# A change to a kernel

A Trainium2 kernel in raw Bass. Each change is traced through the code before it is run; then its result is given, and at the end why.

## The inputs

From the reference program:

~~~python
D_MODEL = 1024
BATCH = 1
SEQ = 512
DEPTH = 2
CHUNK = 64
Q_BLOCK = 128
ROPE_THETA = 10000.0
EPS = 1e-6
NEG_INF = -1e30
A_HEADS = 8
A_KV_HEADS = 2
A_HEAD_DIM = 64
A_WINDOW = 128
A_WIN_CHUNKS = A_WINDOW // CHUNK
MLA_HEADS = 8
MLA_Q_RANK = 256
MLA_KV_RANK = 128
MLA_NOPE = 64
MLA_ROPE = 32
MLA_V = 64
FOX_HEADS = 8
FOX_HEAD_DIM = 64
N_BRANCH = 3
BRANCH_WIDTH = 512
P_HEADS = 8
P_NKEYS = 128
P_EXPERTS = P_NKEYS * P_NKEYS
P_DKEY = 128
P_HALF = P_DKEY // 2
P_TOPK = 16
P_TOKEN_BLOCK = 128
IN_SIZES = (A_HEADS * A_HEAD_DIM, A_KV_HEADS * A_HEAD_DIM, A_KV_HEADS * A_HEAD_DIM,
            MLA_Q_RANK, MLA_KV_RANK, MLA_ROPE,
            FOX_HEADS * FOX_HEAD_DIM, FOX_HEADS * FOX_HEAD_DIM, FOX_HEADS * FOX_HEAD_DIM, FOX_HEADS,
            N_BRANCH * D_MODEL)
IN_COLS = sum(IN_SIZES)
kernel_name = "hybrid_chunk_causal_swa_mla_fox_peer"
~~~

The reference program's inputs, by name, type and shape:

~~~text
x: float32 [1, 512, 1024]
c: float32 [1, 1024]
w_ada: float32 [2, 1024, 6144]
b_ada: float32 [2, 6144]
norm1_g: float32 [2, 1024]
norm2_g: float32 [2, 1024]
w_in: float32 [2, 1024, 5800]
b_gate: float32 [2, 3072]
b_forget: float32 [2, 8]
swa_sink: float32 [2, 8]
swa_qnorm: float32 [2, 64]
swa_knorm: float32 [2, 64]
mla_q_norm: float32 [2, 256]
mla_w_q_up: float32 [2, 256, 768]
mla_kv_norm: float32 [2, 128]
mla_w_kv_up: float32 [2, 128, 1024]
mla_qnorm: float32 [2, 96]
mla_knorm: float32 [2, 96]
fox_qnorm: float32 [2, 64]
fox_knorm: float32 [2, 64]
w_branch: float32 [2, 3, 512, 1024]
w_out: float32 [2, 1024, 1024]
peer_w_q: float32 [2, 1024, 1024]
peer_sub_keys: float32 [2, 2, 128, 64]
peer_u: float32 [2, 16384, 1024]
peer_v: float32 [2, 16384, 1024]
~~~

## The kernel

This version passes the check below. Parts that the changes do not touch are left out, as marked.

~~~python
from contextlib import ExitStack
import numpy as np
import concourse.bass as bass
from concourse import mybir
F32 = mybir.dt.float32
F32R = mybir.dt.float32r
BF16 = mybir.dt.bfloat16
U32 = mybir.dt.uint32
ALU = mybir.AluOpType
ACT = mybir.ActivationFunctionType
AX = mybir.AxisListType
ds = bass.ds
LAYERS = 2
D = 1024
T = 512
KT = D // 128
TT = T // 128
HEADS = 8
PAIRS = HEADS // 2
# ... lines 20 to 24 left out
GROUP = 4
TOKENS = 32
# ... lines 27 to 29 left out
TILES = {
# ... lines 31 to 43 left out
STEPS = {"ada": 6, "norm1": 1, "swa_kv": 1, "swa": PAIRS, "mla_c": 1, "mla": PAIRS, "fox": PAIRS,
# ... lines 45 to 64 left out
class Signal:
    def __init__(self, sem, per_step, credit=1):
        self.sem = sem
        self.per_step = per_step
        self.credit = credit
        self.base, n = {}, credit
        for stage in STAGES:
            self.base[stage] = n
            n += STEPS[stage] * per_step.get(stage, 0)
        self.per_layer = n - credit
    def at(self, stage, layer, step, n):
        return layer * self.per_layer + step * self.per_step.get(stage, 0) + (self.base[stage] + n)
# ... lines 77 to 100 left out
def build_trunk(nc, x_t, stream, vecs, consts, tab_u, tab_v, out_t, route_dram, stages=None, layers=LAYERS):
    stages = stages or STAGES
    ctx = ExitStack()
    with ctx:
        def sb(name, shape, dt=F32):
            return ctx.enter_context(nc.sbuf_tensor(name, shape, dt))
        def sem(name):
            return ctx.enter_context(nc.semaphore(name))
        signals = []
        def signal(name, per_step, credit=1):
            signals.append(Signal(sem(name), per_step, credit))
            return signals[-1]
        C = sb("C", [128, CONST_COLS])
        V = sb("V", [128, VEC_COLS])
# ... lines 115 to 129 stand in the diff
            a = arena[:, at[0]:at[0] + cols]
            at[0] += cols
            if dt != F32:
                a = a.bitcast(dt)
            if len(shape) == 1:
# ... lines 135 to 138 left out
        oT = [carve(4 * T, [4, T]) for _ in range(3)]
# ... lines 140 to 149 left out
        probs = carve(2 * T, [2, T])
        pnorm = carve(2 * T, [2, T])
        probsT = carve(2 * T, [2, T])
        stat = carve(64, [64])
        fgt = carve(4 * T, [4, T])
# ... lines 155 to 160 stand in the diff
        q_peer = carve(2 * T, [2, T])
        sval_cur = carve(2 * TT * 2 * 16, [2, TT, 2, 16])
        sidx_cur = carve(2 * TT * 2 * 16, [2, TT, 2, 16], U32)
        rest = carve(8 * 128, [8, 128])
# ... lines 165 to 174 left out
        pickT = carve(3 * T, [3, T])
        keep = at[0]
        route = [carve(128 * TOKENS, [128, TOKENS]) for _ in range(2)]
        oh_i = carve(2 * 4 * 128, [2, 4, 128])
# ... lines 179 to 189 stand in the diff
        def cst(name):
            a, w = CONST[name]
            return C[:, a:a + w]
        def vec(name):
# ... lines 194 to 198 left out
        setup_done = sem("setup_done")
        vecs_loaded = sem("vecs_loaded")
        cond_sigmoid = sem("cond_sigmoid")
        cond_ready = sem("cond_ready")
# ... lines 203 to 209 stand in the diff
        mod_columns = signal("mod_columns", {"ada": 1})
        mod_drained = signal("mod_drained", {"ada": 1})
        squares = signal("squares", {"norm1": KT, "norm2": KT})
        square_sums = signal("square_sums", {"norm1": KT, "norm2": KT})
# ... lines 214 to 248 left out
        Q = 2 * TOKENS // 4
        onehots = signal("onehots", {"route": Q})
        route_product = signal("route_product", {"route": Q})
        route_copied = signal("route_copied", {"route": Q})
        route_stored = [signal(f"route_stored{b}", {"route": 16}, credit=0) for b in range(2)]
        route_free = [signal(f"route_free{b}", {"route": 1}) for b in range(2)]
        route_loaded = signal("route_loaded", {"dense": 16}, credit=0)
# ... lines 256 to 270 stand in the diff
            return [s for s in STAGES if s in stages_]
        nstage = len(stages)
        def enter(eng, stage, layer):
            eng.wait_ge(boundary, (layer * nstage + stages.index(stage)) * 4 + 1)
# ... lines 275 to 277 left out
        def tile(stage, layer, step, n):
            slots = TILES[stage][1]
            slot, turn = slots[n], slots[:n + 1].count(slots[n])
            loaded = tile_loaded[slot]
            return W[:, slot, :], loaded.sem, loaded.at(stage, layer, step, 16 * turn)
        def earlier(signal, stage, layer, step, n, depth):
            return signal.at(stage, layer, step, max(n - depth + 1, 0))
        def proj_wait(eng, stage, layer, step, n):
            if stage == "mla" and n < 4:
                eng.wait_ge(proj_ready.sem, proj_ready.at(stage, layer, step, n + 1))
            elif stage == "mla_c" and n == 3:
                eng.wait_ge(proj_ready.sem, proj_ready.at(stage, layer, step, 1))
            else:
                t = {"mla": 0, "mla_c": min(n, 3)}.get(stage, n)
                eng.wait_ge(tile_used.sem, tile_used.at(stage, layer, step, t + 1))
# ... lines 293 to 313 left out
        block = ctx.enter_context(nc.Block())
        @block.sync
        def _(sp):
            sp.dma_start(C[:], consts).then_inc(consts_loaded, 16)
            sp.dma_start(xT[:], x_t).then_inc(x_loaded, 16)
            with sp.Fori(0, layers) as layer:
                sp.dma_start(V[:], vecs[layer]).then_inc(vecs_loaded, 16)
                tenant = {}
                count = 0
                for stage in [s for s in stages if s in TILES]:
                    steps, slots = TILES[stage]
                    before = [tenant[s] for s in slots if s in tenant]
                    if before:
                        sp.wait_ge(tile_used.sem, layer * tile_used.per_layer + (max(before) + 1))
                        sp.sem_inc(held, 1)
                    with sp.Fori(0, steps) as step:
# ... lines 330 to 336 stand in the diff
                                src = tab[layer * KEYS + step * GROUP + n % GROUP]
# ... lines 338 to 344 stand in the diff
            sp.dma_start(out_t, xT[:]).then_inc(out_stored, 16)
            sp.wait_ge(out_stored, 16)
        @block.tensor
        def _(pe):
            mm = nc.tensor.matmul
            def product3(out, w, a, first, last):
                mm(out, w[0], a[0], start=first, stop=False)
                mm(out, w[0], a[1], start=False, stop=False)
                return mm(out, w[1], a[0], start=False, stop=last)
            def load_wait(stage, layer, step, n):
                w, loaded, value = tile(stage, layer, step, n)
                pe.wait_ge(loaded, value)
                return w
            def project(out, w, act, width=128, off=0, pitch=128, kts=KT):
                for k in range(kts):
                    last = mm(out, w[:, k * pitch + off:k * pitch + off + width], act[:, k, :],
                              start=(k == 0), stop=(k == kts - 1))
                return last
# ... lines 363 to 369 left out
            def proj_bank(stage, layer, step, n):
                pe.wait_ge(proj_drained.sem, earlier(proj_drained, stage, layer, step, n, 2))
                return P0[n % 2]
            def norm_sums(stage, layer, step, u):
                tiles_, parts, _, _, _, ones, rot = norms(stage)[u]
                first = sum(len(x[0]) for x in norms(stage)[:u])
                for i, n in enumerate(tiles_):
# ... lines 377 to 379 left out
                    elif i == 0:
                        pe.wait_ge(proj_rstd.sem, proj_rstd.at(stage, layer, step, u))
                    last = mm(NS[0:parts, :], ones[0:parts, 0:parts], sq[0:parts, (first + i) % 2, :],
                              start=(i == 0), stop=(i == len(tiles_) - 1))
                last.then_inc(proj_sums.sem, 1)
            def norm_rotate(stage, layer, step, u):
                tiles_, parts, _, _, _, _, rot = norms(stage)[u]
# ... lines 387 to 389 left out
            def values(stage, layer, step, n, w, act, off, pitch, kts, src=0):
                bank = proj_bank(stage, layer, step, n)
                for t in range(TT):
                    for k in range(kts):
                        last = mm(bank[:, t * 128:(t + 1) * 128], act[:, src + k, t * 128:(t + 1) * 128],
                                  w[:, k * pitch + off:k * pitch + off + 128], start=(k == 0), stop=(k == kts - 1))
                last.then_inc(tile_used.sem, 1)
            def attention(stage, layer, step):
# ... lines 398 to 400 left out
                def scores(u):
                    e, i = units[u]
                    rows, q, k = head(stage, e)
                    tiles_ = key_tiles(stage, i)
                    width = len(tiles_) * 128
                    pe.wait_ge(probs_ready.sem, earlier(probs_ready, stage, layer, step, u, 2))
                    if stage == "fox" and i == 0:
                        pe.wait_ge(forget_bias.sem, forget_bias.at(stage, layer, step, e + 1))
                    masked = width if stage == "swa" else 128
                    for lo, hi in ((0, width - masked), (width - masked, width)):
                        if lo == hi:
                            continue
                        out = S0[u % 2][:, lo:hi]
                        plain = hi < width
                        last = mm(out, q[rows, i * 128:(i + 1) * 128],
                                  k[rows, tiles_[0] * 128 + lo:tiles_[0] * 128 + hi],
                                  start=True, stop=plain and stage != "fox")
                        if stage == "fox":
                            bias_rows = slice(64 * e, 64 * e + 40)
                            last = mm(out, fq_head[bias_rows, e, i * 128:(i + 1) * 128], cst("fk")[bias_rows, lo:hi],
                                      start=False, stop=plain)
                    mlo = m0 + (256 - width if stage == "swa" else 0)
                    mm(out, ident16[:], masks16[:, mlo:mlo + masked], start=False, stop=True
                       ).then_inc(scores_ready.sem, 1)
                def turn(u):
# ... lines 426 to 428 left out
                    pe.wait_ge(turned_copied.sem, earlier(turned_copied, stage, layer, step, u, 2))
                    for b in range(n):
                        last = nc.tensor.transpose(T0[u % 2][:, b * 128:(b + 1) * 128],
                                                   pnorm[:, u % 2, b * 128:(b + 1) * 128], cst("ident"))
                    last.then_inc(probs_turned.sem, 1)
                def output(u):
# ... lines 435 to 439 left out
                    for b, kt in enumerate(tiles_):
                        last = mm(O0[64 * e:64 * e + 64, i * 128:(i + 1) * 128], v_cur[:, kt, 64 * e:64 * e + 64],
                                  probsT[:, u % 2, b * 128:(b + 1) * 128], start=(b == 0), stop=(b == len(tiles_) - 1))
                    last.then_inc(unit_out.sem, 1)
# ... lines 444 to 452 left out
            with pe.Fori(0, layers) as layer:
                if "ada" in stages:
# ... lines 455 to 457 left out
                    with pe.Fori(0, STEPS["ada"]) as step:
                        for k in range(KT):
# ... lines 460 to 462 left out
                            for h in range(2):
                                last = mm(PS[h][0:1, :], cond[:, 1, k:k + 1], w[:, h * 512:(h + 1) * 512],
# ... lines 465 to 468 left out
                        for k in range(KT):
                            last = mm(PS[2][:, k:k + 1], row[0:1, k * 128:(k + 1) * 128], cst("one")[0:1, :],
# ... lines 471 to 533 left out
                if "fox" in stages:
                    enter(pe, "fox", layer)
                    with pe.Fori(0, PAIRS) as step:
                        for n in range(2):
                            w = load_wait("fox", layer, step, n)
                            project(proj_bank("fox", layer, step, n)[:], w, hT).then_inc(tile_used.sem, 1)
# ... lines 540 to 546 left out
                if "gates" in stages:
                    enter(pe, "gates", layer)
                    with pe.Fori(0, 4) as step:
                        tile_of = [0, 1, 3, 4, 6, 7]
                        wb = {}
                        for g in range(6):
                            i = g % 3
                            w = load_wait("gates", layer, step, tile_of[g])
                            pe.wait_ge(branch_gated.sem, earlier(branch_gated, "gates", layer, step, g, 2))
                            project(PS[g % 2][:], w, hT).then_inc(tile_used.sem, 1)
                            if g % 2 == 0:
                                wb[g // 2] = load_wait("gates", layer, step, 3 * (g // 2) + 2)
                            last = project(PS[2 + g % 2][:], wb[g // 2][:, (g % 2) * 512:(g % 2) * 512 + 512], oT[i], kts=4)
                            last.then_inc((branch_ready if g % 2 == 0 else tile_used).sem, 1)
                    leave(pe)
                if "w_out" in stages:
                    enter(pe, "w_out", layer)
                    with pe.Fori(0, 2) as step:
                        for n in range(4):
                            w = load_wait("w_out", layer, step, n)
                            pe.wait_ge(mixed.sem, earlier(mixed, "w_out", layer, step, n, 4))
                            project(PS[n][:], w, mixT).then_inc(tile_used.sem, 1)
# ... lines 569 to 571 left out
                if "query" in stages:
                    enter(pe, "query", layer)
                    with pe.Fori(0, 4) as step:
                        for e in range(2):
                            w = load_wait("query", layer, step, e)
                            pe.wait_ge(query_copied.sem, earlier(query_copied, "query", layer, step, e, 2))
                            project(PS[e][:], w, hT).then_inc(tile_used.sem, 1)
                        for e in range(2):
                            pe.wait_ge(query_copied.sem, query_copied.at("query", layer, step, e + 1))
                            pe.wait_ge(key_scores_read.sem, earlier(key_scores_read, "query", layer, step, e, 2))
                            for c in range(2):
                                for t in range(TT):
                                    last = mm(PS[2 + 2 * e + c][:, t * 128:(t + 1) * 128],
                                              q_peer[64 * c:64 * c + 64, e, t * 128:(t + 1) * 128],
                                              vec("keys")[64 * c:64 * c + 64, :], start=True, stop=True)
                            last.then_inc(key_scores.sem, 1)
                    leave(pe)
                if "select" in stages:
                    enter(pe, "select", layer)
                    with pe.Fori(0, TT) as step:
                        pe.wait_ge(picks_copied.sem, picks_copied.at("select", layer, step, 0))
                        pe.wait_ge(picks_ready.sem, picks_ready.at("select", layer, step, 3))
                        for n in range(3):
                            last = nc.tensor.transpose(PS[0][:, n * 128:(n + 1) * 128], pick[:, n, :], cst("ident"))
                        last.then_inc(picks_turned.sem, 1)
                    leave(pe)
                if "route" in stages:
                    enter(pe, "route", layer)
                    with pe.Fori(0, STEPS["route"]) as step:
                        for q in range(Q):
                            pe.wait_ge(onehots.sem, onehots.at("route", layer, step, q + 1))
                            pe.wait_ge(route_copied.sem, earlier(route_copied, "route", layer, step, q, 4))
                            for t in range(4):
                                last = mm(PS[q % 4][:, t * 128:(t + 1) * 128], oh_i[:, q % 2, t, :], oh_j[:, q % 2, t, :],
                                          start=True, stop=True)
                            last.then_inc(route_product.sem, 1)
                    leave(pe)
                if "dense" in stages:
# ... lines 610 to 644 stand in the diff
                    leave(pe)
        @block.scalar
        def _(act):
            chain = Chain(act, scalar_chain)
            fn = nc.scalar.activation
            def stream_norm(stage, layer):
                enter(act, stage, layer)
                chain.begin(stage, layer, 0)
                for k in range(KT):
                    if k >= 2:
                        act.wait_ge(square_sums.sem, square_sums.at(stage, layer, 0, k - 1))
                    fn(sq[:, k % 2, :], xT[:, k, :], ACT.Square).then_inc(squares.sem, 1)
                act.wait_ge(square_sums.sem, square_sums.at(stage, layer, 0, KT))
                chain.link(fn(lnv, NS[:], ACT.Ln, bias=cst("eps"), scale=1.0 / D))
                fn(rstd[:, 0, :], lnv, ACT.Exp, scale=-0.5).then_inc(stream_rstd.sem, 1)
                b = 0 if stage == "norm1" else 3 * KT
                for k in range(KT):
                    act.wait_ge(stream_scaled.sem, stream_scaled.at(stage, layer, 0, k + 1))
                    fn(hT[:, k, :], hT[:, k, :], ACT.Identity, bias=modT[:, b + k:b + k + 1])
                chain.end()
                leave(act)
            def square(stage, layer, step, n, parts, slot):
                proj_wait(act, stage, layer, step, n)
                fn(sq[0:parts, slot % 2, :], P0[n % 2][0:parts, :], ACT.Square).then_inc(proj_squared.sem, 1)
            def norm(stage, layer, step, u):
                tiles_, parts, width, _, _, _, rot = norms(stage)[u]
# ... lines 671 to 674 left out
                chain.link(fn(lnv[0:parts, :], NS[0:parts, :], ACT.Ln, bias=cst("eps")[0:parts, :], scale=1.0 / width))
                first_of = norms(stage)[u - 2][0][-1] + 1 if u >= 2 else 0
                act.wait_ge(proj_drained.sem, proj_drained.at(stage, layer, step, first_of))
                fn(rstd[0:parts, u % 2, :], lnv[0:parts, :], ACT.Exp, scale=-0.5).then_inc(proj_rstd.sem, 1)
            def attention(stage, layer, step):
                units = [(e, i) for e in range(2) for i in range(TT)]
                def expo(u):
# ... lines 682 to 685 left out
                    if stage == "swa":
                        fn(stat[:, 16 + u:17 + u], sinks[:, e:e + 1], ACT.Exp, bias=nm)
                    fn(probs[:, u % 2, 0:width], S0[u % 2][:, 0:width], ACT.Exp, bias=nm,
                       accum_out=stat[:, 8 + u:9 + u]).then_inc(probs_ready.sem, 1)
                def copy(u):
# ... lines 691 to 693 left out
                    act.wait_ge(unit_out.sem, earlier(unit_out, stage, layer, step, u, 2))
                    fn(probsT[:, u % 2, 0:width], T0[u % 2][:, 0:width], ACT.Copy).then_inc(turned_copied.sem, 1)
# ... lines 696 to 701 left out
            fn(ident16[:], cst("ident"), ACT.Copy).then_inc(setup_done, 1)
# ... lines 703 to 705 left out
            with act.Fori(0, layers) as layer:
                if "ada" in stages:
                    enter(act, "ada", layer)
                    act.wait_ge(vecs_loaded, layer * 16 + 16)
                    fn(cond[:, 0, :], vec("c"), ACT.Sigmoid).then_inc(cond_sigmoid, 1)
                    with act.Fori(0, STEPS["ada"]) as step:
                        chain.begin("ada", layer, step)
                        for h in range(2):
                            act.wait_ge(tile_used.sem, tile_used.at("ada", layer, step, 8))
                            if h == 0:
                                act.wait_ge(mod_columns.sem, mod_columns.at("ada", layer, step, 0))
                            fn(row[0:1, h * 512:(h + 1) * 512], PS[h][0:1, :], ACT.Copy).then_inc(row_copied.sem, 1)
# ... lines 718 to 737 left out
                if "gates" in stages:
                    enter(act, "gates", layer)
                    with act.Fori(0, 4) as step:
                        act.wait_ge(bias_copied.sem, bias_copied.at("gates", layer, step, 1))
                        for g in range(6):
                            t = [0, 1, 3, 4, 6, 7][g]
                            act.wait_ge(tile_used.sem, tile_used.at("gates", layer, step, t + 1))
                            act.wait_ge(branch_gated.sem, earlier(branch_gated, "gates", layer, step, g, 2))
                            fn(sig[:, g % 2, :], PS[g % 2][:], ACT.Sigmoid, bias=gate_b[:, g:g + 1]).then_inc(gate_open.sem, 1)
# ... lines 747 to 752 left out
                if "query" in stages:
                    enter(act, "query", layer)
                    with act.Fori(0, 4) as step:
                        for e in range(2):
                            act.wait_ge(tile_used.sem, tile_used.at("query", layer, step, e + 1))
                            act.wait_ge(key_scores.sem, earlier(key_scores, "query", layer, step, e, 2))
                            fn(q_peer[:, e, :], PS[e][:], ACT.Copy).then_inc(query_copied.sem, 1)
                    leave(act)
                if "select" in stages:
                    enter(act, "select", layer)
                    with act.Fori(0, TT) as step:
                        act.wait_ge(pick_shifted.sem, pick_shifted.at("select", layer, step, 1))
                        t2 = top.rearrange("p h k -> p (h k)")
                        fn(t2, t2, ACT.Exp).then_inc(pick_exp.sem, 1)
                    leave(act)
                if "route" in stages:
                    enter(act, "route", layer)
                    with act.Fori(0, STEPS["route"]) as step:
                        for q in range(Q):
# ... lines 772 to 776 left out
                            fn(route[b][:, :, t0:t0 + 4], PS[q % 4][:].rearrange("p (t j) -> p j t", t=4), ACT.Copy
                               ).then_inc(route_copied.sem, 1)
                    leave(act)
                if "dense" in stages:
# ... lines 781 to 806 stand in the diff
                    leave(act)
# ... lines 808 to 814 stand in the diff
                if s.credit:
                    pool.sem_inc(s.sem, s.credit)
            pool.sem_inc(boundary, 1)
            with pool.Fori(0, layers) as layer:
                for stage in stages:
                    enter(pool, stage, layer)
                    if stage == "route":
                        with pool.Fori(0, STEPS["route"]) as step:
# ... lines 823 to 830 left out
                    if stage == "dense":
                        with pool.Fori(0, STEPS["dense"]) as step:
                            for j in range(GROUP):
                                pool.wait_ge(u_hi_done.sem, u_hi_done.at("dense", layer, step, j + 1))
                                raw, _, _ = tile("dense", layer, step, j)
                                nc.gpsimd.tensor_tensor(u_parts[1][:, j % 2, :], raw, u_parts[0][:, j % 2, :].bitcast(F32),
                                                        ALU.subtract).then_inc(u_lo_done.sem, 1)
# ... lines 838 to 841 left out
        def _(dve):
            chain = Chain(dve, vector_chain)
            chain.held = held
            stt, tt, ts = nc.vector.scalar_tensor_tensor, nc.vector.tensor_tensor, nc.vector.tensor_scalar
            def stream_norm(stage, layer):
# ... lines 847 to 851 left out
                chain.link(stt(g, sc, 1.0, vec("norm1" if n1 else "norm2"), ALU.add, ALU.mult))
                dve.wait_ge(stream_rstd.sem, stream_rstd.at(stage, layer, 0, 1))
                for k in range(KT):
                    stt(hT[:, k, :], xT[:, k, :], g[:, k:k + 1], rstd[:, 0, :], ALU.mult, ALU.mult
# ... lines 856 to 858 left out
            def norm(stage, layer, step, u):
                tiles_, parts, _, gains, dests, _, rot = norms(stage)[u]
# ... lines 861 to 879 left out
            def attention(stage, layer, step, o):
                units = [(e, i) for e in range(2) for i in range(TT)]
                def maxi(u):
# ... lines 883 to 886 left out
                    if stage == "swa":
                        chain.link(nc.vector.tensor_reduce(nm, S0[u % 2][:, 0:width], AX.X, ALU.max))
                        ts(nm, nm, sinks[:, e:e + 1], -1.0, ALU.max, ALU.mult).then_inc(max_ready.sem, 1)
# ... lines 890 to 892 left out
                def scale(u):
# ... lines 894 to 900 left out
                    dve.wait_ge(probs_turned.sem, earlier(probs_turned, stage, layer, step, u, 2))
# ... lines 902 to 913 left out
            with dve.Fori(0, layers) as layer:
                if "ada" in stages:
                    enter(dve, "ada", layer)
                    dve.wait_ge(cond_sigmoid, layer + 1)
                    tt(cond[:, 1, :], vec("c"), cond[:, 0, :], ALU.mult).then_inc(cond_ready, 1)
# ... lines 919 to 1005 left out
                if "query" in stages:
                    enter(dve, "query", layer)
                    with dve.Fori(0, 4) as step:
                        chain.begin("query", layer, step)
                        for e in range(2):
# ... lines 1011 to 1015 left out
                            for t, c in cells:
                                s, v, _ = cell(t, c)
# ... lines 1018 to 1043 left out
                if "select" in stages:
                    enter(dve, "select", layer)
                    with dve.Fori(0, TT) as step:
# ... lines 1047 to 1075 left out
                        for half in range(2):
                            chain.link(tt(onehot16, pos_f[:, half, :].unsqueeze(2).broadcast_to([128, 128, 16]),
                                          cst("iota")[:, 0:16].unsqueeze(1).broadcast_to([128, 128, 16]), ALU.is_equal))
                            o4 = onehot16.rearrange("p (h k) c -> p h k c", h=HEADS)
                            chain.link(tt(o4, o4, si[:, :, half, :].unsqueeze(2).broadcast_to([128, HEADS, 16, 16]),
                                          ALU.mult))
# ... lines 1082 to 1088 left out
                        tt(pick[:, 2, :].rearrange("p (h k) -> p h k", h=HEADS), top,
                           esum[:, 1, :].unsqueeze(2).broadcast_to([128, HEADS, 16]), ALU.mult).then_inc(picks_ready.sem, 1)
                        dve.wait_ge(picks_turned.sem, picks_turned.at("select", layer, step, 1))
                        nc.vector.tensor_copy(pickT[:, :, ds(step * 128, 128)],
                                              PS[0][:, 0:384].rearrange("p (n t) -> p n t", n=3)
# ... lines 1094 to 1096 left out
                if "route" in stages:
                    enter(dve, "route", layer)
                    with dve.Fori(0, STEPS["route"]) as step:
                        for q in range(Q):
                            dve.wait_ge(route_product.sem, earlier(route_product, "route", layer, step, q, 2))
                            for t in range(4):
                                tok = step * (2 * TOKENS) + (4 * q + t)
                                ts(oh_i[:, q % 2, t, :], cst("iota"), pickT[:, 0, ds(tok, 1)], None, ALU.is_equal)
                                last = ts(oh_j[:, q % 2, t, :], cst("iota"), pickT[:, 1, ds(tok, 1)],
                                          pickT[:, 2, ds(tok, 1)], ALU.is_equal, ALU.mult)
                            last.then_inc(onehots.sem, 1)
                    leave(dve)
                if "dense" in stages:
                    enter(dve, "dense", layer)
                    for k in range(KT):
                        dve.wait_ge(h_hi_done, layer * KT + (k + 1))
                        tt(h_parts[1][:, k, :], hT[:, k, :], h_parts[0][:, k, :].bitcast(F32), ALU.subtract
                           ).then_inc(h_lo_done, 1)
# ... lines 1115 to 1143 stand in the diff
                    for k in range(KT):
                        stt(xT[:, k, :], mixT[:, k, :], modT[:, 5 * KT + k:5 * KT + k + 1], xT[:, k, :], ALU.mult, ALU.add)
                    leave(dve)
    assert not MISCOUNTED, MISCOUNTED
def lay_constants():
# ... lines 1149 to 1289 left out
~~~

## The check

Each version is built for the chip and then run in the instruction-level simulator with its race detector on. The run must end, and the outputs must be finite and agree with the reference within bounds. A version can fail by a data race, a semaphore race, a deadlock, NaN or inf, wrong values, a read of memory that it has not written, or a refusal by the build. The simulator fills memory that was never written with NaN and refuses most reads of bytes that still belong to an earlier tile.

## Change 1, to the kernel above

~~~diff
--- before.py
+++ after.py
@@ -115,15 +115,14 @@
         ident16 = sb("ident16", [128, 128], BF16)
         masks16 = sb("masks16", [128, 512], BF16)
         xT = sb("xT", [128, KT, T])
-        hT = sb("hT", [128, KT, T])
         mixT = sb("mixT", [128, KT, T])
         W = sb("W", [128, SLOTS, 1024])
         cond = sb("cond", [128, 2, KT])
-        row = sb("row", [1, 1024])
         modT = sb("modT", [128, 6 * KT])
         gain = sb("gain", [128, 2 * KT])
         gq = sb("gq", [128, 3])
         mixer_memory = ExitStack()
+        hT = mixer_memory.enter_context(nc.sbuf_tensor("hT", [128, KT, T], F32))
         arena = mixer_memory.enter_context(nc.sbuf_tensor("arena", [128, 22 * 1024], F32))
         at = [0]
         def carve(cols, shape, dt=F32):
@@ -155,6 +154,7 @@
         fq_head = carve(2 * T, [2, T])
         sig, gated = probs, pnorm
         gate_b = carve(8, [8])
+        row = fgt.rearrange("p a n -> p (a n)")[0:1, 0:1024]
         sinks = carve(2, [2])
         assert at[0] <= 22 * 1024, at[0]
         at[0] = 0
@@ -179,11 +179,12 @@
         oh_j = carve(2 * 4 * 128, [2, 4, 128])
         assert at[0] <= 22 * 1024
         mixer_memory.close()
-        h_parts = [sb("h_hi", [128, KT, T], F32R), sb("h_lo", [128, KT, T], F32R)]
+        h_lo = sb("h_lo", [128, KT, T], F32R)
+        h_parts = [sb("h_hi", [128, KT, T], F32R), h_lo]
         u_parts = [sb("u_hi", [128, 2, 1024], F32R), sb("u_lo", [128, 2, 1024], F32R)]
         v_parts = [sb("v_hi", [128, GROUP, 1024], F32R), sb("v_lo", [128, GROUP, 1024], F32R)]
         a_parts = [sb("a_hi", [128, GROUP, T], F32R), sb("a_lo", [128, GROUP, T], F32R)]
-        act_out = sb("act_out", [128, 2, T])
+        act_out = sb("act_out", [128, GROUP, T])
         g_cur = sb("g_cur", [128, T // TOKENS, GROUP * TOKENS])
         PS = [ctx.enter_context(nc.psum_tensor(f"bank{i}", [128, 512], F32)) for i in range(8)]
         P0, S0, T0, O0, NS = PS[0:2], PS[2:4], PS[4:6], PS[6], PS[7]
@@ -203,7 +204,7 @@
         sum_cleared = sem("sum_cleared")
         tile_loaded = [signal(f"tile_loaded{s}", {n: 16 * k.count(s) for n, (_, k) in TILES.items()}, credit=0)
                        for s in range(SLOTS)]
-        tile_used = signal("tile_used", {n: len(k) for n, (_, k) in TILES.items()}, credit=8)
+        tile_used = signal("tile_used", {n: len(k) for n, (_, k) in TILES.items() if n != "dense"}, credit=8)
         boundary = sem("boundary")
         held = sem("held")
         row_copied = signal("row_copied", {"ada": 2})
@@ -256,15 +257,17 @@
         h_hi_done = sem("h_hi_done")
         h_lo_done = sem("h_lo_done")
         u_hi_done = signal("u_hi_done", {"dense": GROUP})
-        u_lo_done = signal("u_lo_done", {"dense": GROUP})
+        u_lo_done = signal("u_lo_done", {"dense": GROUP}, credit=GROUP)
         v_hi_done = signal("v_hi_done", {"dense": GROUP})
-        v_lo_done = signal("v_lo_done", {"dense": GROUP})
-        activation_product = signal("activation_product", {"dense": GROUP})
+        v_lo_done = signal("v_lo_done", {"dense": GROUP}, credit=GROUP)
+        u_used = signal("u_used", {"dense": GROUP}, credit=GROUP)
+        v_used = signal("v_used", {"dense": GROUP}, credit=GROUP)
+        gelu_done = signal("gelu_done", {"dense": GROUP}, credit=GROUP)
+        weighted = signal("weighted", {"dense": GROUP})
         a_hi_done = signal("a_hi_done", {"dense": GROUP})
-        gelu_done = signal("gelu_done", {"dense": GROUP})
-        weighted = signal("weighted", {"dense": GROUP})
+        a_lo_done = signal("a_lo_done", {"dense": GROUP}, credit=GROUP)
         y_ready = signal("y_ready", {"dense": KT - 1})
-        y_added = signal("y_added", {"dense": KT})
+        y_added = signal("y_added", {"dense": KT}, credit=GROUP)
         vector_chain = signal("vector_chain", VECTOR_LINKS)
         scalar_chain = signal("scalar_chain", SCALAR_LINKS)
         def used(stages_):
@@ -330,7 +333,11 @@
                         for n, slot in enumerate(slots):
                             same = [i - len(slots) for i in range(len(slots)) if slots[i] == slot] + \
                                    [i for i in range(n) if slots[i] == slot]
-                            if steps > 1 or same[-1] >= 0:
+                            if stage == "dense" and n < GROUP:
+                                sp.wait_ge(u_lo_done.sem, u_lo_done.at("dense", layer, step, n - 1))
+                            elif stage == "dense":
+                                sp.wait_ge(v_lo_done.sem, v_lo_done.at("dense", layer, step, n + 1 - 2 * GROUP))
+                            elif steps > 1 or same[-1] >= 0:
                                 sp.wait_ge(tile_used.sem, tile_used.at(stage, layer, step, same[-1] + 1))
                             if stage == "dense":
                                 tab = tab_u if n < GROUP else tab_v
@@ -338,7 +345,8 @@
                             else:
                                 src = stream[layer * STREAM_TILES + step * len(slots) + (count + n)]
                             sp.dma_start(W[:, slot, :], src).then_inc(tile_loaded[slot].sem, 16)
-                            tenant[slot] = tile_used.base[stage] + (steps - 1) * len(slots) + n
+                            if stage != "dense":
+                                tenant[slot] = tile_used.base[stage] + (steps - 1) * len(slots) + n
                     count += steps * len(slots)
                 sp.wait_ge(boundary, (layer + 1) * (nstage * 4) + 1)
                 sp.sem_inc(held, 1)
@@ -610,35 +618,34 @@
                     enter(pe, "dense", layer)
                     pe.wait_ge(h_lo_done, (layer + 1) * KT)
                     pe.sem_inc(held, 1)
-                    with pe.Fori(0, STEPS["dense"]) as step:
+                    def scores(step, ahead=0):
                         for j in range(GROUP):
-                            pe.wait_ge(u_lo_done.sem, u_lo_done.at("dense", layer, step, j + 1))
-                            pe.wait_ge(gelu_done.sem, earlier(gelu_done, "dense", layer, step, j, 4))
+                            n = ahead * GROUP + j + 1
+                            pe.wait_ge(u_lo_done.sem, u_lo_done.at("dense", layer, step, n))
+                            pe.wait_ge(gelu_done.sem, gelu_done.at("dense", layer, step, n - GROUP))
                             for k in range(KT):
                                 last = product3(PS[j][:], [u[:, j % 2, k * 128:(k + 1) * 128] for u in u_parts],
                                                 [h[:, k, :] for h in h_parts], k == 0, k == KT - 1)
-                            last.then_inc(tile_used.sem, 1)
-                        def apply(m, j):
-                            if m == 0:
-                                pe.wait_ge(v_lo_done.sem, v_lo_done.at("dense", layer, step, j + 1))
-                                pe.wait_ge(weighted.sem, weighted.at("dense", layer, step, j + 1))
-                            if j == 0:
-                                pe.wait_ge(y_added.sem, earlier(y_added, "dense", layer, step, m, 4))
-                            last = product3(PS[4 + m % 4][:], [v[:, j, m * 128:(m + 1) * 128] for v in v_parts],
-                                            [a[:, j, :] for a in a_parts], j == 0, j == GROUP - 1)
-                            if m == KT - 1:
-                                last.then_inc(tile_used.sem, 1)
-                            elif j == GROUP - 1:
-                                last.then_inc(y_ready.sem, 1)
-                        for j in range(GROUP - 1):
-                            apply(0, j)
-                        for j in range(GROUP - 1):
-                            apply(1, j)
-                        apply(0, GROUP - 1)
-                        apply(1, GROUP - 1)
-                        for m in range(2, KT):
+                            last.then_inc(u_used.sem, 1)
+                    def outputs(step):
+                        for m in range(KT):
                             for j in range(GROUP):
-                                apply(m, j)
+                                if m == 0:
+                                    pe.wait_ge(v_lo_done.sem, v_lo_done.at("dense", layer, step, j + 1))
+                                    pe.wait_ge(a_lo_done.sem, a_lo_done.at("dense", layer, step, j + 1))
+                                if j == 0:
+                                    pe.wait_ge(y_added.sem, y_added.at("dense", layer, step, m - 3))
+                                last = product3(PS[4 + m % 4][:], [v[:, j, m * 128:(m + 1) * 128] for v in v_parts],
+                                                [a[:, j, :] for a in a_parts], j == 0, j == GROUP - 1)
+                                if m == KT - 1:
+                                    last.then_inc(v_used.sem, 1)
+                                elif j == GROUP - 1:
+                                    last.then_inc(y_ready.sem, 1)
+                    scores(0)
+                    with pe.Fori(0, STEPS["dense"] - 1) as step:
+                        scores(step, ahead=1)
+                        outputs(step)
+                    outputs(STEPS["dense"] - 1)
                     leave(pe)
                 if "final" in stages:
                     enter(pe, "final", layer)
@@ -781,26 +788,50 @@
                     enter(act, "dense", layer)
                     for k in range(KT):
                         fn(h_parts[0][:, k, :], hT[:, k, :], ACT.Copy).then_inc(h_hi_done, 1)
-                    with act.Fori(0, STEPS["dense"]) as step:
-                        def lead(n):
-                            raw, loaded, value = tile("dense", layer, step, n)
-                            act.wait_ge(loaded, value)
-                            j = n % GROUP
-                            if n < GROUP:
-                                act.wait_ge(tile_used.sem, tile_used.at("dense", layer, step, j - 1) if j >= 2
-                                            else tile_used.at("dense", layer, step, j - GROUP - 1))
-                                fn(u_parts[0][:, j % 2, :], raw, ACT.Copy).then_inc(u_hi_done.sem, 1)
-                            else:
-                                fn(v_parts[0][:, j, :], raw, ACT.Copy).then_inc(v_hi_done.sem, 1)
-                        lead(0)
-                        lead(1)
+                    def lead_u(step, j, ahead=0):
+                        raw, loaded, _ = tile("dense", layer, step, j)
+                        act.wait_ge(loaded, tile_loaded[TILES["dense"][1][j]].at(
+                            "dense", layer, step, 32 * ahead + 16 * (j // 2 + 1)))
+                        act.wait_ge(u_used.sem, u_used.at("dense", layer, step, ahead * GROUP + j - 1))
+                        fn(u_parts[0][:, j % 2, :], raw, ACT.Copy).then_inc(u_hi_done.sem, 1)
+                    def lead_v(step, j):
+                        raw, loaded, value = tile("dense", layer, step, GROUP + j)
+                        act.wait_ge(loaded, value)
+                        act.wait_ge(v_used.sem, v_used.at("dense", layer, step, j + 1 - GROUP))
+                        fn(v_parts[0][:, j, :], raw, ACT.Copy).then_inc(v_hi_done.sem, 1)
+                    def gelu(step, j, ahead=0):
+                        n = ahead * GROUP + j + 1
+                        act.wait_ge(u_used.sem, u_used.at("dense", layer, step, n))
+                        act.wait_ge(a_lo_done.sem, a_lo_done.at("dense", layer, step, n - GROUP))
+                        fn(act_out[:, j, :], PS[j][:], ACT.Gelu).then_inc(gelu_done.sem, 1)
+                    def lead_next(step, j, ahead=0):
+                        if j < GROUP - 2:
+                            lead_u(step, j + 2, ahead)
+                        else:
+                            lead_u(step, j + 2 - GROUP, ahead + 1)
+                    def lead_vs(step, j):
+                        if j < GROUP - 1:
+                            lead_v(step, j)
+                        if j == GROUP - 2:
+                            lead_v(step, j + 1)
+                    lead_u(0, 0)
+                    lead_u(0, 1)
+                    for j in range(GROUP):
+                        gelu(0, j)
+                        lead_next(0, j)
+                    with act.Fori(0, STEPS["dense"] - 2) as step:
                         for j in range(GROUP):
-                            act.wait_ge(tile_used.sem, tile_used.at("dense", layer, step, j + 1))
-                            act.wait_ge(weighted.sem, earlier(weighted, "dense", layer, step, j, 2))
-                            fn(act_out[:, j % 2, :], PS[j][:], ACT.Gelu).then_inc(gelu_done.sem, 1)
-                            if j + 2 < GROUP:
-                                lead(j + 2)
-                            lead(GROUP + j)
+                            lead_vs(step, j)
+                            gelu(step, j, ahead=1)
+                            lead_next(step, j, ahead=1)
+                    step = STEPS["dense"] - 2
+                    for j in range(GROUP):
+                        lead_vs(step, j)
+                        gelu(step, j, ahead=1)
+                        if j < GROUP - 2:
+                            lead_next(step, j, ahead=1)
+                    for j in range(GROUP):
+                        lead_v(step + 1, j)
                     leave(act)
                 if "final" in stages:
                     enter(act, "final", layer)
@@ -808,7 +839,7 @@
         @block.gpsimd
         def _(pool):
             def load_routes(layer, step):
-                pool.wait_ge(activation_product.sem, activation_product.at("dense", layer, step, 0))
+                pool.wait_ge(weighted.sem, weighted.at("dense", layer, step, 0))
                 pool.dma_start(g_cur[:], route_dram[:, :, ds(step * (GROUP * TOKENS), GROUP * TOKENS)]
                                ).then_inc(route_loaded.sem, 16)
             for s in signals:
@@ -1115,29 +1146,41 @@
                     nc.vector.memset(mixT[:], 0.0).then_inc(sum_cleared, 1)
                     dve.wait_ge(sum_cleared, layer + 1)
                     dve.sem_inc(held, 1)
-                    with dve.Fori(0, STEPS["dense"]) as step:
-                        for j in range(GROUP):
-                            if j == 0:
-                                dve.wait_ge(route_loaded.sem, route_loaded.at("dense", layer, step, 16))
-                            dve.wait_ge(gelu_done.sem, gelu_done.at("dense", layer, step, j + 1))
-                            a3 = act_out[:, j % 2, :].rearrange("p (g t) -> p g t", t=TOKENS)
-                            tt(a3, a3, g_cur[:, :, j * TOKENS:(j + 1) * TOKENS], ALU.mult
-                               ).then_inc(activation_product.sem, 1)
-                            dve.wait_ge(activation_product.sem, activation_product.at("dense", layer, step, j + 1))
-                            nc.vector.tensor_copy(a_parts[0][:, j, :], act_out[:, j % 2, :]).then_inc(a_hi_done.sem, 1)
-                            dve.wait_ge(a_hi_done.sem, a_hi_done.at("dense", layer, step, j + 1))
-                            tt(a_parts[1][:, j, :], act_out[:, j % 2, :], a_parts[0][:, j, :].bitcast(F32),
-                               ALU.subtract).then_inc(weighted.sem, 1)
-                            dve.wait_ge(v_hi_done.sem, v_hi_done.at("dense", layer, step, j + 1))
-                            raw, _, _ = tile("dense", layer, step, GROUP + j)
-                            tt(v_parts[1][:, j, :], raw, v_parts[0][:, j, :].bitcast(F32), ALU.subtract
-                               ).then_inc(v_lo_done.sem, 1)
+                    def weigh(step, j, ahead=0):
+                        n = ahead * GROUP + j + 1
+                        if j == 0:
+                            dve.wait_ge(route_loaded.sem, route_loaded.at("dense", layer, step, 16 * (ahead + 1)))
+                        dve.wait_ge(gelu_done.sem, gelu_done.at("dense", layer, step, n))
+                        a3 = act_out[:, j, :].rearrange("p (g t) -> p g t", t=TOKENS)
+                        tt(a3, a3, g_cur[:, :, j * TOKENS:(j + 1) * TOKENS], ALU.mult).then_inc(weighted.sem, 1)
+                    def split(step, j):
+                        dve.wait_ge(weighted.sem, weighted.at("dense", layer, step, j + 1))
+                        dve.wait_ge(v_used.sem, v_used.at("dense", layer, step, j + 1 - GROUP))
+                        nc.vector.tensor_copy(a_parts[0][:, j, :], act_out[:, j, :]).then_inc(a_hi_done.sem, 1)
+                        dve.wait_ge(a_hi_done.sem, a_hi_done.at("dense", layer, step, j + 1))
+                        tt(a_parts[1][:, j, :], act_out[:, j, :], a_parts[0][:, j, :].bitcast(F32),
+                           ALU.subtract).then_inc(a_lo_done.sem, 1)
+                        dve.wait_ge(v_hi_done.sem, v_hi_done.at("dense", layer, step, j + 1))
+                        raw, _, _ = tile("dense", layer, step, GROUP + j)
+                        tt(v_parts[1][:, j, :], raw, v_parts[0][:, j, :].bitcast(F32), ALU.subtract
+                           ).then_inc(v_lo_done.sem, 1)
+                    def add_up(step):
                         for m in range(KT):
                             if m < KT - 1:
                                 dve.wait_ge(y_ready.sem, y_ready.at("dense", layer, step, m + 1))
                             else:
-                                dve.wait_ge(tile_used.sem, tile_used.at("dense", layer, step, 2 * GROUP))
+                                dve.wait_ge(v_used.sem, v_used.at("dense", layer, step, GROUP))
                             tt(mixT[:, m, :], mixT[:, m, :], PS[4 + m % 4][:], ALU.add).then_inc(y_added.sem, 1)
+                    for j in range(GROUP):
+                        weigh(0, j)
+                    with dve.Fori(0, STEPS["dense"] - 1) as step:
+                        for j in range(GROUP):
+                            split(step, j)
+                            weigh(step, j, ahead=1)
+                        add_up(step)
+                    for j in range(GROUP):
+                        split(STEPS["dense"] - 1, j)
+                    add_up(STEPS["dense"] - 1)
                     leave(dve)
                 if "final" in stages:
                     enter(dve, "final", layer)
~~~

### Trace

1. Hunks in order.
 - Allocation: `hT` moves into `mixer_memory` ahead of `arena`. `row` becomes partition 0 of `fgt`. `h_lo` is allocated before `h_hi`. `act_out` grows from 2 to `GROUP` slots.
 - Semaphores: `tile_used` loses its dense counts. `u_lo_done`, `v_lo_done`, `gelu_done` and `y_added` get credit 4. `u_used`, `v_used` and `a_lo_done` are new; `activation_product` is gone.
 - Sync: dense loads wait on `u_lo_done`/`v_lo_done`, and `tenant` skips dense.
 - Tensor: scores of step s+1 (banks 0-3) run before outputs of step s (banks 4-7).
 - Scalar, vector: the same one-step skew. Pool: `load_routes` waits on `weighted`.

2. Space. The released region is 16 KiB (`hT`) plus 88 KiB (arena, 22*1024*4 = 90112 B). Placed there afterwards: h_lo 16, h_hi 16, u 16, v 32, a 16, act_out 8, g_cur 8 = 112 KiB. Before, 108 KiB stood there beside a permanent 16 KiB `hT` and a 4 KiB `row`, so the peak falls by about 16 KiB.

3. Does `h_lo` destroy `hT` too early? With stack release and the same shape, `h_lo` falls on `hT` byte for byte. Scalar writes `h_hi[k]` from `hT[k]`; vector waits `h_hi_done >= layer*KT+k+1`, then computes `h_lo[k] = hT[k] - h_hi[k]` in place. Scalar may be reading k+1 meanwhile, which is a different slice. `h_hi` begins at the arena's start and is not over `hT`. Tensor waits `h_lo_done >= (layer+1)*KT`. The next write of `hT` is in norm1 of the next layer, behind `enter`.

4. `g_cur`: h_hi 16384 + u 16384 + v 32768 + a 16384 + act_out 8192 = 90112, so `g_cur` starts exactly where the arena ends and overlaps no route buffer. `row` over `fgt`: `row` belongs to ada and `fgt` to a later stage, separated by `enter`. The lines that fill `fgt` are left out; dense already overwrote parts of the arena each layer, so a value kept across layers is not a reasonable assumption.

5. Load waits. `lead_u` expects 16*(j//2+1) and 32 per step, so the U tiles alternate between two slots; the slot list is left out. For n=2, sync waits `u_lo_done` at 1 (4+1=5): tile 0 is split, and its scalar read came before. For n=0 of step s the count is 4s-1, so tile 2 of step s-1 is done. V: n=4 waits 4s-3, V tile 0 of the step before. At step 0 the smallest values are 3 and 1, met by the credit of 4. Two loads on one slot semaphore never overlap, because the second waits for a reader of the first. The earlier stage's tenants are still covered by `max(before) + 1`, and all dense increments of `tile_used` are gone, so `per_layer` agrees.

6. U buffers. Tile i goes to half i%2; `u_used.at(ahead*4 + j - 1)` means product i-2 is complete. Pool writes `u_lo` after `u_hi_done`, hence after the same event. Trips: the prologue leads u(0,0), u(0,1), then (0,2), (0,3), (1,0), (1,1). The loop at step 0 leads (1,2), (1,3), (2,0), (2,1). Its last trip S-3 reaches (S-1,1); the tail leads (S-1,2) and (S-1,3). No tile is missing or doubled, and loaded value 64+16 for (2,0) is right.

7. Score banks: for n=5 tensor waits `gelu_done` 4+1, gelu (0,0). `act_out[j]`: gelu n waits `a_lo_done` at n-4, after both reads by `split`. `a_parts[j]` and `v_parts[j]`: `v_used.at(j+1-4)`, incremented by the m=7 product, the last reader of index j. Output banks: m=0 waits 8s-3, the previous step's m=4 in bank 4; m=4 waits 1, this step's m=0.

8. Same-engine vector chains. `split` waits on `weighted` before reading the in-place product, then on `a_hi_done`. `mixT[m]` at s+1: tensor waited for 8s+m+5 adds, more than the 8s+m+1 needed, and vector waits on `y_ready` or `v_used`. The Trainium skill warns (VectorE: DVE Perf Modes) that a same-engine read after write needs a semaphore; these waits supply it.

9. Deadlock in the skew? Sync issues u(2,0) after v(1,3), which waits v_lo(0,3). That needs v_hi(0,3); `lead_vs` issues it at j=2, ahead of gelu(1,2) and `lead_u(2,0)`. Vector reaches split(0,3) after weigh(1,2), whose gelu(1,2) precedes `lead_u(2,0)`. This closes. In a middle trip scalar blocks in `lead_v(s,0)` on v_used(s-1,0); tensor then runs outputs(s-1) after scores(s), and u(s,*) and gelu(s,*) are already issued, so that moves. At the tail, `lead_v(S-1,0)` waits on outputs(S-2), whose V tiles and a_parts are all led earlier.

10. Route loads. weigh(1,0) waits `route_loaded` 32, and the load of g(1) waits for four `weighted` of step 0, all in the vector prologue. Where does pool issue it? Suppose only after u_lo(1,3): u_hi(1,3) follows gelu(1,1), which needs a_lo(0,1), which vector issues after weigh(1,0), which needs g(1). That would be a cycle. Issued after j=0, 1 or 2 it is not: u_hi(1,2) needs only gelu(1,0) and a_lo(0,0), both ahead of weigh(1,0). The call site is in left-out lines, between the `tensor_tensor` and the end of the pool body, so the cycle is not established. Each load waits for all `weighted` of the step before, so `g_cur` is not overwritten early.

11. `weighted` keeps credit 1: split waits 1+4s+j+1, written by weigh(s,j). `a_lo_done` and `v_lo_done` with credit 4: tensor waits 4+4s+j+1. Pool adds each `s.credit` before it raises `boundary`. Semaphores grow by two; the total is not printed.

12. Weighing: the printed lines close every reuse. The riskiest new access is `h_lo` over `hT`, closed by `h_hi_done` and elementwise identity of addresses. The residual risk is the unseen place of `load_routes`, which could only give a deadlock. The forecast is a pass.

Verdict before the run: it passes the check (chance of passing: 75 in 100).

### Result

The version passed the check.

## Why change 1 passed

A near version deadlocked:

~~~text
DeadlockException: Deadlock detected!
simulate(): machine quiescent with 7 timeline(s) still parked — deadlock:
  Core 0: ACT waits for SP, SP waits for DVE, DVE waits for ACT.
  The program has branches, so an instruction said to be still to come may never run.
  Core 0: ACT is stuck at I-3703 (EventSemaphore, just before kernel.py:796): tile_loaded4 (Sem112) is 384 and must be >= 400. SP I-118 (DMACopy, kernel.py:347) adds 16 on each pass of its loop, and SP is stuck in that loop at I-541; 6 more instructions would add to it.
[cut]
~~~

From that version to this one:

~~~diff
--- before.py
+++ after.py
@@ -810,4 +810,9 @@
                         else:
                             lead_u(step, j + 2 - GROUP, ahead + 1)
+                    def lead_vs(step, j):
+                        if j < GROUP - 1:
+                            lead_v(step, j)
+                        if j == GROUP - 2:
+                            lead_v(step, j + 1)
                     lead_u(0, 0)
                     lead_u(0, 1)
@@ -817,10 +822,10 @@
                     with act.Fori(0, STEPS["dense"] - 2) as step:
                         for j in range(GROUP):
-                            lead_v(step, j)
+                            lead_vs(step, j)
                             gelu(step, j, ahead=1)
                             lead_next(step, j, ahead=1)
                     step = STEPS["dense"] - 2
                     for j in range(GROUP):
-                        lead_v(step, j)
+                        lead_vs(step, j)
                         gelu(step, j, ahead=1)
                         if j < GROUP - 2:
~~~

The place that breaks most easily is the scalar engine's run-ahead in `lead_next`. Sync issues loads in a fixed order, so u(s+2,0) comes after v(s+1,3). The load of v(s+1,3) waits on `v_lo_done.at("dense", layer, step, n + 1 - 2 * GROUP)` with n = 7. That is v_lo(s,3), written by vector only after `v_hi_done` for the same tile.

In the near version scalar issued `lead_v(step, j)` once per j. At j = 2 it went on through `gelu` to `lead_u(s+2,0)` while v_hi(s,3) was due only at j = 3. Scalar then waits for a load, sync for v_lo(s,3), and vector for v_hi(s,3). The message prints this ring: "ACT waits for SP, SP waits for DVE, DVE waits for ACT". Scalar is stuck with `tile_loaded4` at 384 against 400, one load of 16 short. The wait is the one in `lead_u`: the message places it just before kernel.py:796, and by the hunk headers line 796 is the `fn(u_parts[0][:, j % 2, :], raw, ACT.Copy)` of `lead_u`.

Here `if j == GROUP - 2: lead_v(step, j + 1)` issues v_hi(s,3) at j = 2, before `lead_u(s+2,0)`, so sync can pass. The extra `lead_v` needs only v(s,3) loaded and v_used(s-1,3), neither of which depends on later scalar work. The deciding rule comes from the code's issue order and waits; the message confirms the ring.

On a chip. No chip run of this version is shown, and a pass in the simulator leaves that open.

The trace in hindsight. The forecast was right. Step 9 decided it: it followed u(2,0) to v(1,3), to v_lo(0,3), to v_hi(0,3), and closed the ring with `lead_vs` at j = 2. That is the ring the near version ran into. Recounted: v(1,3) waits for 4 + 4 on `v_lo_done`, four of them credit; u(2,0) waits for 64 + 16 = 80 within dense.



Step 12 ranked `h_lo` over `hT` as the riskiest access, but the near run shows the lead order was the tighter place. Step 10 rested on the left-out place of `load_routes`; the pass settles that it forms no ring in the simulator. Steps 4 and 5 leaned on left-out `fgt` fills and slot lists, and the check found no fault there.

To carry over. When one engine's work is skewed a step ahead of a loader that issues in fixed order, follow each run-ahead load back through the loads queued before it, and check that every release they wait on comes from work the engine issues before it blocks.
